# A change to a kernel

A Trainium2 kernel in Tile for eight cores. Each change is traced through the code before it is run; then its result is given, and at the end why.

## The inputs

From the reference program:

~~~python
D_MODEL = 2048
BATCH = 1
SEQ = 256
DEPTH = 1
ATTN_HEADS = 8
HEAD_DIM = 128
ATTN_WIDTH = ATTN_HEADS * HEAD_DIM
CONV_WIDTH = D_MODEL // 2
CONV_K = 3
MOBA_BLOCK = 256
MOBA_TOP_K = 3
QUERY_CHUNK = 64
D_FF = 4 * D_MODEL
PLE_DIM = 256
RMS_EPS = 1e-6
IN_SIZES = (ATTN_WIDTH, ATTN_WIDTH, ATTN_WIDTH, CONV_WIDTH, CONV_WIDTH, CONV_WIDTH, D_MODEL, D_MODEL)
IN_COLS = sum(IN_SIZES)
kernel_name = 'hybrid_moba_shortconv_block'
_drawn_inputs = setup_float32
def setup_float32(seed: int = 0) -> dict:
    key = jax.random.key(0)
    ks = jax.random.split(key, 16)
    f32 = jnp.float32
    def nrm(k, shape, scale):
        return jax.random.normal(k, shape, f32) * scale
    def gain(k, shape):
        return 1.0 + 0.05 * jax.random.normal(k, shape, f32)
    return {
        'x': nrm(ks[0], (BATCH, SEQ, D_MODEL), 1.0),
        'p': nrm(ks[1], (DEPTH, BATCH, SEQ, PLE_DIM), 1.0),
        'g_mix': gain(ks[2], (DEPTH, D_MODEL)),
        'w_in': nrm(ks[3], (DEPTH, D_MODEL, IN_COLS), D_MODEL ** -0.5),
        'g_q': gain(ks[4], (DEPTH, HEAD_DIM)),
        'g_k': gain(ks[5], (DEPTH, HEAD_DIM)),
        'w_conv': nrm(ks[6], (DEPTH, CONV_K, CONV_WIDTH), CONV_K ** -0.5),
        'w_attn_out': nrm(ks[7], (DEPTH, ATTN_WIDTH, D_MODEL), ATTN_WIDTH ** -0.5),
        'w_conv_out': nrm(ks[8], (DEPTH, CONV_WIDTH, D_MODEL), CONV_WIDTH ** -0.5),
        'w_o': nrm(ks[9], (DEPTH, D_MODEL, D_MODEL), D_MODEL ** -0.5),
        'g_mlp': gain(ks[10], (DEPTH, D_MODEL)),
        'w_up': nrm(ks[11], (DEPTH, D_MODEL, D_FF), D_MODEL ** -0.5),
        'w_down': nrm(ks[12], (DEPTH, D_FF, D_MODEL), D_FF ** -0.5),
        'g_ple': gain(ks[13], (DEPTH, D_MODEL)),
        'w_ple_gate': nrm(ks[14], (DEPTH, D_MODEL, D_MODEL), D_MODEL ** -0.5),
        'w_ple_proj': nrm(ks[15], (DEPTH, PLE_DIM, D_MODEL), PLE_DIM ** -0.5),
    }
def setup_float32(seed=0):
    import zlib
    import numpy as np
    out = dict(_drawn_inputs(seed))
    spreads = {}
    factors = {'g_q': 8.0, 'g_k': 8.0, 'g_ple': 23.076}
    for name, (base, spread) in spreads.items():
        noise = np.random.default_rng([zlib.crc32(name.encode()), seed]).standard_normal(out[name].shape)
        drawn = base * np.exp(spread * noise) if base else spread * noise
        out[name] = __import__('jax').numpy.asarray(drawn.astype(out[name].dtype))
    for name, factor in factors.items():
        out[name] = (out[name] * factor).astype(out[name].dtype)
    return out
def setup_inputs():
    return {k: jnp.asarray(v).astype(jnp.bfloat16) for k, v in setup_float32(0).items()}
~~~

## The kernel

This version passes the check below.

~~~python
import concourse.bass as bass
from concourse import mybir
BF = mybir.dt.bfloat16
F32 = mybir.dt.float32
ALU = mybir.AluOpType
ACTF = mybir.ActivationFunctionType
AX = mybir.AxisListType
G = [list(range(8))]
A8 = ("core_a", "core_b", "hbm")
EPS = 1e-6
NEG = -1e30
DEPTH = 3
def input_shard_spec():
    return {
        "w_attn_out": (None, None, A8),
        "w_conv_out": (None, None, A8),
        "w_o": (None, None, A8),
        "w_up": (None, None, A8),
        "w_down": (None, A8, None),
        "w_ple_gate": (None, None, A8),
        "w_ple_proj": (None, None, A8),
        "g_mlp": (None, A8),
        "g_ple": (None, A8),
    }
def kernel(tc, ins, outs):
    nc = tc.nc
    out = outs[0]
    pid = nc.sync.partition_id()
    V, S, P, T = nc.vector, nc.scalar, nc.gpsimd, nc.tensor
    SYNC = mybir.DependencyInfo(mybir.DependencyClass.Sync, mybir.DependencyReason.DATA)
    with tc.sbuf_pool(name="w", bufs=1) as wp, tc.sbuf_pool(name="ar", bufs=1) as ar, tc.sbuf_pool(name="sb", bufs=1) as sb, tc.psum_pool(name="ps", bufs=6) as ps, tc.psum_pool(name="pt", bufs=2) as pt:
        uid = [0]
        def tl(shape, dt=F32, pool=sb, tag=None):
            uid[0] += 1
            kw = {"tag": tag} if tag else {}
            return pool.tile(shape, dt, name=f"t{uid[0]}", **kw)
        def at_(off, shape, dt=F32):
            uid[0] += 1
            return ar.tile(shape, dt, name=f"a{uid[0]}", offset=off)
        def mmp(shape, dt=F32):
            uid[0] += 1
            return ps.tile(shape, dt, name=f"m{uid[0]}", tag="mm")
        def smp(shape, dt=F32):
            uid[0] += 1
            return pt.tile(shape, dt, name=f"s{uid[0]}", tag="sm")
        half = (nc.gpsimd.partition_id() // 2) * 256
        idf = tl([128, 128])
        P.memset(idf[:], 0.0)
        P.affine_select(out=idf[:], in_=idf[:], compare_op=ALU.not_equal, fill=1.0, base=0, pattern=[[-1, 128]], channel_multiplier=1)
        idb = tl([128, 128], BF)
        P.tensor_copy(out=idb[:], in_=idf[:])
        gr = tl([16, 128], BF)
        warm = tl([1, 1])
        V.memset(warm[:], 1.0)
        S.activation(out=warm[:], in_=warm[:], func=ACTF.Sqrt)
        S.dma_start(out=gr[:], in_=ins["g_mix"][0].rearrange("(k p) -> k p", p=128))
        gr2 = tl([12, 128], BF)
        P.dma_start(out=gr2[4:5, :], in_=ins["g_q"][:, :])
        P.dma_start(out=gr2[5:6, :], in_=ins["g_k"][:, :])
        P.dma_start(out=gr2[0:2, :], in_=ins["g_mlp"][0].rearrange("(k p) -> k p", p=128))
        P.dma_start(out=gr2[2:4, :], in_=ins["g_ple"][0].rearrange("(k p) -> k p", p=128))
        for j in range(2):
            P.dma_start(out=gr2[6 + 3 * j:9 + 3 * j, :], in_=ins["w_conv"][0, :, bass.ds(half + 128 * j, 128)])
        loads = []
        def load(dst, src, after=None):
            d = nc.sync.dma_start(out=dst, in_=src)
            if after is not None:
                tc.add_manual_dep(d.ins, after.ins.name, SYNC, reason="behind exchange")
            if len(loads) >= DEPTH:
                tc.add_manual_dep(d.ins, loads[-DEPTH].ins.name, SYNC, reason="pace")
            loads.append(d)
            return d
        xt = at_(40 * 1024, [128, 2, 2048], BF)
        xv = ins["x"][0].rearrange("(t p) c -> p t c", p=128)
        for q in range(4):
            nc.sync.dma_start(out=xt[:, :, 512 * q:512 * q + 512], in_=xv[:, :, 512 * q:512 * q + 512])
        epsc = tl([128, 1])
        P.memset(epsc[:], EPS)
        mhalf = tl([128, 1])
        P.memset(mhalf[:], -0.5)
        mask = tl([128, 256])
        P.memset(mask[:], 0.0)
        P.affine_select(out=mask[:, 128:256], in_=mask[:, 128:256], compare_op=ALU.is_ge, fill=NEG, base=0, pattern=[[-1, 128]], channel_multiplier=1)
        inv128 = tl([128, 128], BF)
        P.memset(inv128[:], 1.0 / 128)
        onec = tl([128, 2], BF)
        P.memset(onec[:], 1.0)
        wz = {}
        seg0 = (pid % 2) * 3072 + (pid // 2) * 256
        def load_z(nm, base, off, n=2):
            wz[nm] = at_(off * 1024, [128, 16, 256], BF)
            sv = ins["w_in"][0, :, bass.ds(base, 256)].rearrange("(k p) c -> p k c", p=128)
            m = 16 // n
            for i in range(n):
                load(wz[nm][:, m * i:m * i + m, :], sv[:, m * i:m * i + m, :])
        load_z("s1", seg0 + 1024, 8, 4)
        load_z("s0", seg0, 0)
        load_z("s2", seg0 + 2048, 16)
        load_z("ga", pid * 256 + 6144, 24)
        load_z("gc", pid * 256 + 8192, 32)
        wao = tl([128, 8, 256], BF, wp)
        load(wao[:], ins["w_attn_out"][0].rearrange("(k p) c -> p k c", p=128))
        wco = tl([128, 8, 256], BF, wp)
        load(wco[:], ins["w_conv_out"][0].rearrange("(k p) c -> p k c", p=128))
        wo = tl([128, 16, 256], BF, wp)
        def load_wo(i, after=None):
            load(wo[:, 8 * i:8 * i + 8, :], ins["w_o"][0, 1024 * i:1024 * i + 1024, :].rearrange("(k p) c -> p k c", p=128), after)
        load_wo(0)
        pn = tl([128, 2, 256], BF)
        load(pn[:], ins["p"][0, 0].rearrange("(t p) c -> p t c", p=128))
        wpp = tl([128, 2, 256], BF, wp)
        load(wpp[:], ins["w_ple_proj"][0].rearrange("(k p) c -> p k c", p=128))
        ENG = mybir.EngineType
        PEQ = tc.manual_schedule(engines={ENG.PE, ENG.Activation, ENG.DVE})
        PEQ.__enter__()
        hT = at_(48 * 1024, [128, 16, 256], BF)
        gT = tl([128, 28])
        tps = [mmp([128, 4, 256], BF) for _ in range(4)]
        def xpose(q):
            for k in range(4):
                for t in range(2):
                    T.transpose(tps[q][:, k, 128 * t:128 * t + 128], xt[:, t, 512 * q + 128 * k:512 * q + 128 * k + 128], idb[:])
        def xevac(q):
            if q != 2:
                V.tensor_tensor(out=hT[:, 4 * q:4 * q + 4, :], in0=tps[q][:], in1=gT[:, 4 * q:4 * q + 4].unsqueeze(2).to_broadcast([128, 4, 256]), op=ALU.mult)
            else:
                for k in range(4):
                    S.activation(out=hT[:, 4 * q + k, :], in_=tps[q][:, k, :], func=ACTF.Copy, scale=gT[:, 4 * q + k:4 * q + k + 1])
        ssx = tl([128, 2, 4])
        junk = tl([128, 512], BF)
        def xstat(q):
            for t in range(2):
                S.activation(out=junk[:], in_=xt[:, t, 512 * q:512 * q + 512], func=ACTF.Square, accum_out=ssx[:, t, q:q + 1])
        xpose(0)
        gps = smp([128, 16], BF)
        T.transpose(gps[:], gr[:], idb[0:16, 0:16])
        V.tensor_copy(out=gT[:, 0:16], in_=gps[:])
        xstat(0)
        xevac(0)
        xpose(1)
        xevac(1)
        xstat(1)
        xpose(2)
        xevac(2)
        xpose(3)
        xevac(3)
        xstat(2)
        xstat(3)
        ms = tl([128, 2])
        V.tensor_reduce(out=ms[:], in_=ssx[:], axis=AX.X, op=ALU.add)
        rstd = tl([128, 2])
        S.activation(out=rstd[:], in_=ms[:], func=ACTF.Sqrt, scale=1.0 / 2048, bias=epsc[:])
        V.reciprocal(out=rstd[:], in_=rstd[:])
        def bcast_rows(dst, col):
            rep = tl([128, 128], tag="rep")
            V.tensor_copy(out=rep[:], in_=col.to_broadcast([128, 128]))
            bp = smp([128, 128])
            T.matmul(bp[:], rep[:], idf[:], start=True, stop=True)
            V.tensor_copy(out=dst, in_=bp[:])
        def zseg(nm, n=2):
            p_ = mmp([128, 2, 256])
            m = 16 // n
            for q in range(n):
                for j in range(2):
                    for k in range(m * q, m * q + m):
                        T.matmul(p_[:, j, :], wz[nm][:, k, 128 * j:128 * j + 128], hT[:, k, :], start=(k == 0 and j == 0), stop=(k == 15 and j == 1))
            return p_
        z1 = zseg("s1", 4)
        gps2 = smp([128, 12], BF)
        T.transpose(gps2[:], gr2[:], idb[0:12, 0:12])
        rbc = tl([128, 256])
        for t in range(2):
            bcast_rows(rbc[:, 128 * t:128 * t + 128], rstd[:, t:t + 1])
        rbb = rbc[:].unsqueeze(1).to_broadcast([128, 2, 256])
        def evac(zp, off):
            raw = at_(off, [128, 2, 256])
            V.tensor_tensor(out=raw[:], in0=zp[:], in1=rbb, op=ALU.mult)
            sq = at_(off + 2048, [128, 2, 256], BF)
            S.activation(out=sq[:], in_=raw[:], func=ACTF.Square)
            return raw, sq
        def rownorm(sq):
            mp = smp([128, 4])
            for j in range(2):
                for t in range(2):
                    T.matmul(mp[:, 2 * j + t:2 * j + t + 1], sq[:, j, 128 * t:128 * t + 128], onec[:, 0:1], start=True, stop=True)
            r = tl([128, 4])
            S.activation(out=r[:], in_=mp[:], func=ACTF.Sqrt, scale=1.0 / 128, bias=epsc[:])
            V.reciprocal(out=r[:], in_=r[:])
            return r
        ccs, ksq = evac(z1, 56 * 1024)
        V.tensor_copy(out=gT[:, 16:28], in_=gps2[:])
        gqk = tl([128, 1])
        V.scalar_tensor_tensor(out=gqk[:], in0=gT[:, 20:21], scalar=128.0 ** -0.5, in1=gT[:, 21:22], op0=ALU.mult, op1=ALU.mult)
        z0 = mmp([128, 2, 256])
        for j in range(2):
            for k in range(16):
                T.matmul(z0[:, j, :], wz["s0"][:, k, 128 * j:128 * j + 128], hT[:, k, :], start=(k == 0), stop=(k == 15))
            if j == 0:
                rk = rownorm(ksq)
                rep4 = at_(59 * 1024, [128, 4, 128])
                V.tensor_copy(out=rep4[:], in_=rk[:].unsqueeze(2).to_broadcast([128, 4, 128]))
        kbp = mmp([128, 4, 128])
        for i in range(4):
            T.matmul(kbp[:, i, :], rep4[:, i, :], idf[:], start=True, stop=True)
        qn, qsq = evac(z0, 64 * 1024)
        kn = at_(61 * 1024, [128, 2, 256])
        V.scalar_tensor_tensor(out=kn[:].rearrange("p a b -> p (a b)"), in0=ccs[:].rearrange("p a b -> p (a b)"), scalar=gqk[:], in1=kbp[:].rearrange("p a b -> p (a b)"), op0=ALU.mult, op1=ALU.mult)
        sps = {}
        def scores(h):
            nk = 128 * (h + 1)
            sps[h] = mmp([128, 2, nk])
            for j in range(2):
                T.matmul(sps[h][:, j, :], qn[:, j, 128 * h:128 * h + 128], kn[:, j, 0:nk], start=True, stop=True)
        vp = mmp([128, 2, 256])
        vn = tl([128, 2, 256], BF)
        for t in range(2):
            if t == 1:
                rq = rownorm(qsq)
                S.activation(out=warm[:], in_=warm[:], func=ACTF.Exp)
                scores(0)
            for k in range(16):
                T.matmul(vp[:, t, :], hT[:, k, 128 * t:128 * t + 128], wz["s2"][:, k, :], start=(k == 0), stop=(k == 15))
            S.activation(out=vn[:, t, :], in_=vp[:, t, :], func=ACTF.Copy, scale=rstd[:, t:t + 1])
        scores(1)
        PEQ.__exit__(None, None, None)
        PEQ = tc.manual_schedule(engines={ENG.PE, ENG.SP})
        PEQ.__enter__()
        r1 = [tl([128, 8, 256], BF) for _ in range(2)]
        r2 = [tl([128, 8, 256], BF) for _ in range(2)]
        r3 = [tl([128, 8, 256], BF) for _ in range(2)]
        r3s = [tl([128, 8, 1]) for _ in range(2)]
        r4 = [[tl([128, 8, 128], BF) for _ in range(2)] for _ in range(2)]
        r5 = [[tl([128, 8, 128], BF) for _ in range(2)] for _ in range(2)]
        r5s = [tl([128, 8, 1]) for _ in range(2)]
        r6 = [tl([128, 8, 256], BF) for _ in range(2)]
        shared = [*r1, *r2, *r3, *r3s, *r4[0], *r4[1], *r5[0], *r5[1], *r5s, *r6]
        with tc.collective(replica_groups=G, shared_outs=[b[:] for b in shared], sems=len(shared)) as cx:
            slot = {id(b): s for b, s in zip(shared, cx.sems)}
            def gather(dst, src):
                inc = cx.remote_dma_broadcast_einops(dst[:], src, remote_sem=slot[id(dst)], repeat="R p f -> S p R f")
                cx.wait_inc(slot[id(dst)], inc, acquire=[dst[:]])
            def a2a(dst, src):
                inc = cx.remote_dma_broadcast_einops(dst[:], src, remote_sem=slot[id(dst)], rearrange="R p S f -> S p R f")
                cx.wait_inc(slot[id(dst)], inc, acquire=[dst[:]])
            ta = at_(12 * 1024, [128, 2, 256])
            tg = {"ga": ta, "gc": at_(14 * 1024, [128, 2, 256])}
            gpt = {}
            def gates(h, nm, js=(0, 1)):
                hs = slice(128 * h, 128 * h + 128)
                if 0 in js:
                    gpt[nm] = mmp([128, 2, 128])
                gp = gpt[nm]
                for j in js:
                    for k in range(16):
                        T.matmul(gp[:, j, :], wz[nm][:, k, 128 * j:128 * j + 128], hT[:, k, hs], start=(k == 0), stop=(k == 15))
                if 1 in js:
                    gz = tl([128, 2, 128], tag="gz")
                    V.tensor_tensor(out=gz[:], in0=gp[:], in1=rbc[:, hs].unsqueeze(1).to_broadcast([128, 2, 128]), op=ALU.mult)
                    S.activation(out=tg[nm][:, :, hs], in_=gz[:], func=ACTF.Tanh, scale=0.5)
            cand = [tl([128, 2, 256], BF) for _ in range(2)]
            vpid = nc.vector.partition_id()
            par = vpid % 2
            sms, pTs_ = {}, {}
            def softmax(h):
                nk = 128 * (h + 1)
                sm = at_(8192 + 1024 * h, [128, 2, nk])
                for j in range(2):
                    V.scalar_tensor_tensor(out=sm[:, j, :], in0=sps[h][:, j, :], scalar=rq[:, 2 * j + h:2 * j + h + 1], in1=mask[:, 256 - nk:256], op0=ALU.mult, op1=ALU.add)
                nm_ = tl([128, 2])
                V.tensor_reduce(out=nm_[:], in_=sm[:], axis=AX.X, op=ALU.max, negate=True)
                ls = tl([128, 2])
                for j in range(2):
                    S.activation(out=sm[:, j, :], in_=sm[:, j, :], func=ACTF.Exp, bias=nm_[:, j:j + 1], accum_out=ls[:, j:j + 1])
                rl = tl([128, 2])
                V.reciprocal(out=rl[:], in_=ls[:])
                pb = at_(6144 + 512 * h, [128, 2, nk], BF)
                for j in range(2):
                    V.tensor_scalar(out=pb[:, j, :], in0=sm[:, j, :], scalar1=rl[:, j:j + 1], scalar2=None, op0=ALU.mult)
                sms[h] = pb
            def ptrans(h):
                nk = 128 * (h + 1)
                tp = mmp([128, 2, nk], BF)
                for j in range(2):
                    for i in range(h + 1):
                        T.transpose(tp[:, j, 128 * i:128 * i + 128], sms[h][:, j, 128 * i:128 * i + 128], idb[:])
                pT = at_(4608 + 512 * h, [128, 2, nk], BF)
                V.tensor_copy(out=pT[:], in_=tp[:])
                pTs_[h] = pT
            def pv(h):
                ov = mmp([128, 256])
                for j in range(2):
                    for i in range(h + 1):
                        T.matmul(ov[:, 128 * j:128 * j + 128], vn[:, i, 128 * j:128 * j + 128], pTs_[h][:, j, 128 * i:128 * i + 128], start=(i == 0), stop=(i == h))
                S.activation(out=cand[h][:, 0], in_=ov[:], func=ACTF.Copy)
            def pay(h):
                pay = tl([128, 256], BF)
                d = V.tensor_copy(out=pay[:], in_=cand[h][:, bass.ds(par, 1)].rearrange("p a b -> p (a b)"))
                gather(r1[h], pay[:])
                return d
            u = at_(0, [128, 2, 258])
            cy = at_(2560, [128, 2, 256])
            def conv_in():
                xTp = smp([128, 2, 256], BF)
                for j in range(2):
                    for t in range(2):
                        T.transpose(xTp[:, j, 128 * t:128 * t + 128], vn[:, t, 128 * j:128 * j + 128], idb[:])
                P.memset(u[:, :, 0:2], 0.0)
                V.tensor_tensor(out=u[:, :, 2:258], in0=xTp[:], in1=ccs[:], op=ALU.mult)
            def conv(h):
                hs = slice(128 * h, 128 * h + 128)
                for j in range(2):
                    V.tensor_scalar(out=cy[:, j, hs], in0=u[:, j, 128 * h:128 * h + 128], scalar1=gT[:, 22 + 3 * j:23 + 3 * j], scalar2=None, op0=ALU.mult)
                    for i in (1, 2):
                        V.scalar_tensor_tensor(out=cy[:, j, hs], in0=u[:, j, 128 * h + i:128 * h + i + 128], scalar=gT[:, 22 + 3 * j + i:23 + 3 * j + i], in1=cy[:, j, hs], op0=ALU.mult, op1=ALU.add)
                V.tensor_tensor(out=cand[h][:, 1].rearrange("p (a b) -> p a b", a=2), in0=qn[:, :, hs], in1=cy[:, :, hs], op=ALU.mult)
            wup, wdn = [], []
            def load_up(i, q, after=None):
                if q == 0:
                    wup.append(tl([128, 16, 256], BF, wp) if i < 3 else at_(56 * 1024, [128, 16, 256], BF))
                load(wup[i][:, 8 * q:8 * q + 8, :], ins["w_up"][0, 1024 * q:1024 * q + 1024, 256 * i:256 * i + 256].rearrange("(k p) c -> p k c", p=128), after)
            def load_down(i):
                wdn.append(tl([128, 2048], BF, wp) if i < 3 else at_((0, 4, 32, 36, 64)[i - 3] * 1024, [128, 2048], BF))
                load(wdn[i][:], ins["w_down"][0, 128 * i:128 * i + 128, :])
            def outproj(h):
                hs = slice(128 * h, 128 * h + 128)
                parts = []
                for i, (w, nm) in enumerate(((wao, "ga"), (wco, "gc"))):
                    yp = mmp([128, 2, 128])
                    for j in range(2):
                        for k in range(8):
                            T.matmul(yp[:, j, :], w[:, k, 128 * j:128 * j + 128], r1[h][:, 2 * (k // 2) + i, 128 * (k % 2):128 * (k % 2) + 128], start=(k == 0), stop=(k == 7))
                    m = tl([128, 2, 128], tag="m" + nm)
                    V.scalar_tensor_tensor(out=m[:], in0=tg[nm][:, :, hs], scalar=1.0, in1=yp[:], op0=ALU.add, op1=ALU.mult)
                    parts.append(m)
                mg = tl([128, 2, 128], BF)
                d = V.tensor_tensor(out=mg[:], in0=parts[0][:], in1=parts[1][:], op=ALU.add)
                gather(r2[h], mg[:].rearrange("p a b -> p (a b)"))
                return d
            xo = tl([128, 2, 256], BF)
            xoT = tl([128, 2, 256])
            pph = tl([128, 2, 256])
            def own_x():
                V.tensor_copy(out=xo[:], in_=xt[:, :, bass.ds(vpid * 256, 256)])
                xop = smp([128, 2, 256], BF)
                for j in range(2):
                    for t in range(2):
                        T.transpose(xop[:, j, 128 * t:128 * t + 128], xo[:, t, 128 * j:128 * j + 128], idb[:])
                V.tensor_copy(out=xoT[:], in_=xop[:])
            def pproj():
                pTp = smp([128, 2, 256], BF)
                for j in range(2):
                    for t in range(2):
                        T.transpose(pTp[:, j, 128 * t:128 * t + 128], pn[:, t, 128 * j:128 * j + 128], idb[:])
                pTs = tl([128, 2, 256], BF)
                V.tensor_copy(out=pTs[:], in_=pTp[:])
                def mm():
                    for t in range(2):
                        pp = smp([128, 256])
                        for k in range(2):
                            T.matmul(pp[:], pTs[:, k, 128 * t:128 * t + 128], wpp[:, k, :], start=(k == 0), stop=(k == 1))
                        S.activation(out=pph[:, t, :], in_=pp[:], func=ACTF.Copy, scale=0.5)
                return mm
            r1T = at_(20 * 1024, [128, 2, 256])
            r1g = at_(22 * 1024, [128, 2, 256])
            def oproj(h):
                hs = slice(128 * h, 128 * h + 128)
                rp = mmp([128, 2, 128])
                for j in range(2):
                    for k in range(16):
                        T.matmul(rp[:, j, :], wo[:, k, 128 * j:128 * j + 128], r2[h][:, k // 2, 128 * (k % 2):128 * (k % 2) + 128], start=(k == 0), stop=(k == 15))
                V.scalar_tensor_tensor(out=r1T[:, :, hs], in0=rp[:], scalar=0.5, in1=xoT[:, :, hs], op0=ALU.mult, op1=ALU.add)
                h2 = tl([128, 2, 128], BF)
                d = V.tensor_tensor(out=h2[:], in0=r1T[:, :, hs], in1=gT[:, 16:18].unsqueeze(2).to_broadcast([128, 2, 128]), op=ALU.mult)
                gather(r3[h], h2[:].rearrange("p a b -> p (a b)"))
                V.tensor_tensor(out=r1g[:, :, hs], in0=r1T[:, :, hs], in1=gT[:, 18:20].unsqueeze(2).to_broadcast([128, 2, 128]), op=ALU.mult)
                sq = tl([128, 2, 128], BF)
                S.activation(out=sq[:], in_=r1T[:, :, hs], func=ACTF.Square)
                return d, sq
            def sums1(h, sq):
                sp = smp([128, 1])
                for j in range(2):
                    T.matmul(sp[:], sq[:, j, :], onec[:, 0:1], start=(j == 0), stop=(j == 1))
                ss = tl([128, 1])
                V.tensor_copy(out=ss[:], in_=sp[:])
                gather(r3s[h], ss[:])
            uT = [at_((16 + 2 * i) * 1024, [128, 8, 128], BF) for i in range(2)]
            r1bc = [tl([128, 128]) for _ in range(2)]
            r1rep = {}
            def rms1(h):
                s_ = tl([128, 1])
                V.tensor_reduce(out=s_[:], in_=r3s[h][:].rearrange("p a b -> p (a b)"), axis=AX.X, op=ALU.add)
                V.tensor_scalar(out=s_[:], in0=s_[:], scalar1=1.0 / 2048, scalar2=EPS, op0=ALU.mult, op1=ALU.add)
                i_ = tl([128, 1])
                V.reciprocal(out=i_[:], in_=s_[:])
                r1rep[h] = tl([128, 128])
                V.tensor_copy(out=r1rep[h][:], in_=i_[:].to_broadcast([128, 128]))
            def rms1_mm(h):
                bp = smp([128, 128])
                T.matmul(bp[:], r1rep[h][:], idf[:], start=True, stop=True)
                V.tensor_copy(out=r1bc[h][:], in_=bp[:])
            def up(h, f):
                p_ = mmp([128, 128])
                for k in range(16):
                    T.matmul(p_[:], wup[f // 2][:, k, 128 * (f % 2):128 * (f % 2) + 128], r3[h][:, k // 2, 128 * (k % 2):128 * (k % 2) + 128], start=(k == 0), stop=(k == 15))
                rl = tl([128, 128], tag="relu%d" % (f % 2))
                S.activation(out=rl[:], in_=p_[:], func=ACTF.Relu)
                V.tensor_tensor(out=uT[h][:, f, :], in0=rl[:], in1=rl[:], op=ALU.mult)
            def scale_a2a(h, j, tiles):
                sd = at_((48 + 4 * h + 2 * j) * 1024, [128, 8, 128], BF)
                for g in range(2):
                    V.tensor_tensor(out=sd[:, 4 * g:4 * g + 4, :], in0=tiles[g][:], in1=r1bc[h][:].unsqueeze(1).to_broadcast([128, 4, 128]), op=ALU.mult)
                a2a(r4[h][j], sd[:])
            def down0():
                ts = [[mmp([128, 4, 128]) for _ in range(2)] for _ in range(2)]
                for f in range(8):
                    for j in range(2):
                        for g in range(2):
                            for i in range(4):
                                c = 2 * (4 * g + i) + j
                                T.matmul(ts[j][g][:, i, :], wdn[f][:, 128 * c:128 * c + 128], uT[0][:, f, :], start=(f == 0 and i == 0), stop=(f == 7 and i == 3))
                for j in range(2):
                    scale_a2a(0, j, ts[j])
            q0 = [at_((10 + i) * 1024, [128, 256]) for i in range(2)]
            r2T = at_(8 * 1024, [128, 2, 256])
            ssp, gps_ = {}, {}
            def reduce2(h, j):
                hs = slice(128 * h, 128 * h + 128)
                ap_ = mmp([128, 128])
                for r in range(8):
                    T.matmul(ap_[:], idb[:], r4[h][j][:, r, :], start=(r == 0), stop=(r == 7))
                h3 = tl([128, 128], BF)
                V.scalar_tensor_tensor(out=h3[:], in0=ap_[:], scalar=gT[:, 18 + j:19 + j], in1=r1g[:, j, hs], op0=ALU.mult, op1=ALU.add)
                gather(r5[h][j], h3[:])
                V.tensor_tensor(out=r2T[:, j, hs], in0=ap_[:], in1=r1T[:, j, hs], op=ALU.add)
                sq = tl([128, 128], BF)
                S.activation(out=sq[:], in_=r2T[:, j, hs], func=ACTF.Square)
                return sq
            def sums2(h, sqs):
                sp = smp([128, 1])
                for j in range(2):
                    T.matmul(sp[:], sqs[j][:], onec[:, 0:1], start=(j == 0), stop=(j == 1))
                ss = tl([128, 1])
                V.tensor_copy(out=ss[:], in_=sp[:])
                gather(r5s[h], ss[:])
            def base2(h):
                hs = slice(128 * h, 128 * h + 128)
                qp = smp([128, 256])
                for j in range(2):
                    T.transpose(qp[:, 128 * j:128 * j + 128], r2T[:, j, hs], idf[:])
                V.tensor_tensor(out=q0[h][:], in0=qp[:], in1=pph[:, h, :], op=ALU.add)
            def rms2(h):
                s_ = tl([128, 1])
                V.tensor_reduce(out=s_[:], in_=r5s[h][:].rearrange("p a b -> p (a b)"), axis=AX.X, op=ALU.add)
                V.tensor_scalar(out=s_[:], in0=s_[:], scalar1=4.0 / 2048, scalar2=4 * EPS, op0=ALU.mult, op1=ALU.add)
                i_ = tl([128, 1])
                P.tensor_tensor(out=i_[:], in0=s_[:], in1=mhalf[:, 0:1], op=ALU.pow)
                return i_
            def gate_mm(h, j):
                if j == 0:
                    gps_[h] = mmp([128, 256])
                for r in range(8):
                    T.matmul(gps_[h][:], r5[h][j][:, r, :], wg[:, 2 * r + j, :], start=(j == 0 and r == 0), stop=(j == 1 and r == 7))
            def finish(h, i_):
                t_ = tl([128, 256], tag="gt")
                S.activation(out=t_[:], in_=gps_[h][:], func=ACTF.Tanh, scale=i_[:, 0:1])
                V.tensor_tensor(out=t_[:], in0=t_[:], in1=pph[:, h, :], op=ALU.mult)
                o_ = tl([128, 256], BF)
                V.tensor_tensor(out=o_[:], in0=t_[:], in1=q0[h][:], op=ALU.add)
                gather(r6[h], o_[:])
                nc.sync.dma_start(out=out[0, 128 * h:128 * h + 128, :], in_=r6[h][:].rearrange("p a b -> p (a b)"))
            def down1(j):
                ts = [mmp([128, 4, 128]) for _ in range(2)]
                for g in range(2):
                    for i in range(4):
                        c = 2 * (4 * g + i) + j
                        for f in range(8):
                            T.matmul(ts[g][:, i, :], wdn[f][:, 128 * c:128 * c + 128], uT[1][:, f, :], start=(f == 0), stop=(f == 7))
                scale_a2a(1, j, ts)
            softmax(0)
            gates(0, "ga")
            conv_in()
            conv(0)
            softmax(1)
            gates(0, "gc", (0,))
            ptrans(0)
            gates(0, "gc", (1,))
            pv(0)
            p0 = pay(0)
            conv(1)
            own_x()
            gates(1, "ga", (0,))
            ptrans(1)
            ppm = pproj()
            gates(1, "ga", (1,))
            pv(1)
            p1 = pay(1)
            ppm()
            load_wo(1, p0)
            load_up(0, 0, p1)
            m0 = outproj(0)
            gates(1, "gc")
            load_up(0, 1, m0)
            d0, s0 = oproj(0)
            m1 = outproj(1)
            load_up(1, 0, d0)
            load_up(1, 1, m1)
            for f in range(2):
                up(0, f)
            d1, s1 = oproj(1)
            load_up(2, 0, d1)
            load_up(2, 1)
            load_up(3, 0)
            load_up(3, 1)
            for f in range(8):
                load_down(f)
            wg = at_(24 * 1024, [128, 16, 256], BF)
            for i in range(2):
                load(wg[:, 8 * i:8 * i + 8, :], ins["w_ple_gate"][0, 1024 * i:1024 * i + 1024, :].rearrange("(k p) c -> p k c", p=128))
            sums1(0, s0)
            for f in range(2, 4):
                up(0, f)
            sums1(1, s1)
            for f in range(4):
                up(1, f)
            rms1(0)
            rms1(1)
            for c in (2, 3):
                for h in range(2):
                    for f in (2 * c, 2 * c + 1):
                        up(h, f)
            rms1_mm(0)
            rms1_mm(1)
            down0()
            down1(0)
            sq = [reduce2(0, j) for j in range(2)]
            down1(1)
            sums2(0, sq)
            base2(0)
            sq = [reduce2(1, 0)]
            gate_mm(0, 0)
            gate_mm(0, 1)
            sq.append(reduce2(1, 1))
            gate_mm(1, 0)
            sums2(1, sq)
            base2(1)
            i0 = rms2(0)
            finish(0, i0)
            gate_mm(1, 1)
            i1 = rms2(1)
            finish(1, i1)
            PEQ.__exit__(None, None, None)
~~~

## The check

Each version is built for the chip and then run in the instruction-level simulator with its race detector on. The run must end, and the outputs must be finite and agree with the reference within bounds. A version can fail by a data race, a semaphore race, a deadlock, NaN or inf, wrong values, a read of memory that it has not written, or a refusal by the build. The simulator fills memory that was never written with NaN and refuses most reads of bytes that still belong to an earlier tile. Tile gives a tile its slot at its first write; tiles of one tag take their slots in the order in which the code first writes them, while other ready work may be reordered; a deadlock over slots is found when the kernel is built.

## Change 1, to the kernel above

~~~diff
--- before.py
+++ after.py
@@ -52,6 +52,8 @@
         gr = tl([16, 128], BF)
         warm = tl([1, 1])
         V.memset(warm[:], 1.0)
+        dm = tl([128, 512], BF)
+        V.memset(dm[:], 0.0)
         S.activation(out=warm[:], in_=warm[:], func=ACTF.Sqrt)
         S.dma_start(out=gr[:], in_=ins["g_mix"][0].rearrange("(k p) -> k p", p=128))
         gr2 = tl([12, 128], BF)
@@ -131,6 +133,9 @@
         def xstat(q):
             for t in range(2):
                 S.activation(out=junk[:], in_=xt[:, t, 512 * q:512 * q + 512], func=ACTF.Square, accum_out=ssx[:, t, q:q + 1])
+        wps = mmp([128, 512])
+        for _ in range(4):
+            T.matmul(wps[:], dm[:, 0:128], dm[:], start=True, stop=True)
         xpose(0)
         gps = smp([128, 16], BF)
         T.transpose(gps[:], gr[:], idb[0:16, 0:16])
@@ -192,10 +197,11 @@
         gqk = tl([128, 1])
         V.scalar_tensor_tensor(out=gqk[:], in0=gT[:, 20:21], scalar=128.0 ** -0.5, in1=gT[:, 21:22], op0=ALU.mult, op1=ALU.mult)
         z0 = mmp([128, 2, 256])
-        for j in range(2):
-            for k in range(16):
-                T.matmul(z0[:, j, :], wz["s0"][:, k, 128 * j:128 * j + 128], hT[:, k, :], start=(k == 0), stop=(k == 15))
-            if j == 0:
+        for q in range(2):
+            for j in range(2):
+                for k in range(8 * q, 8 * q + 8):
+                    T.matmul(z0[:, j, :], wz["s0"][:, k, 128 * j:128 * j + 128], hT[:, k, :], start=(k == 0 and j == 0), stop=(k == 15 and j == 1))
+            if q == 0:
                 rk = rownorm(ksq)
                 rep4 = at_(59 * 1024, [128, 4, 128])
                 V.tensor_copy(out=rep4[:], in_=rk[:].unsqueeze(2).to_broadcast([128, 4, 128]))
@@ -213,17 +219,41 @@
                 T.matmul(sps[h][:, j, :], qn[:, j, 128 * h:128 * h + 128], kn[:, j, 0:nk], start=True, stop=True)
         vp = mmp([128, 2, 256])
         vn = tl([128, 2, 256], BF)
-        for t in range(2):
-            if t == 1:
+        for q in range(2):
+            for t in range(2):
+                for k in range(8 * q, 8 * q + 8):
+                    T.matmul(vp[:, t, :], hT[:, k, 128 * t:128 * t + 128], wz["s2"][:, k, :], start=(k == 0 and t == 0), stop=(k == 15 and t == 1))
+            if q == 0:
                 rq = rownorm(qsq)
                 S.activation(out=warm[:], in_=warm[:], func=ACTF.Exp)
                 scores(0)
-            for k in range(16):
-                T.matmul(vp[:, t, :], hT[:, k, 128 * t:128 * t + 128], wz["s2"][:, k, :], start=(k == 0), stop=(k == 15))
+        sms, lss, pTs_ = {}, {}, {}
+        def smax_a(h):
+            nk = 128 * (h + 1)
+            sm = at_(8192 + 1024 * h, [128, 2, nk])
+            for j in range(2):
+                V.scalar_tensor_tensor(out=sm[:, j, :], in0=sps[h][:, j, :], scalar=rq[:, 2 * j + h:2 * j + h + 1], in1=mask[:, 256 - nk:256], op0=ALU.mult, op1=ALU.add)
+            nm_ = tl([128, 2])
+            V.tensor_reduce(out=nm_[:], in_=sm[:], axis=AX.X, op=ALU.max, negate=True)
+            ls = tl([128, 2])
+            for j in range(2):
+                S.activation(out=sm[:, j, :], in_=sm[:, j, :], func=ACTF.Exp, bias=nm_[:, j:j + 1], accum_out=ls[:, j:j + 1])
+            sms[h], lss[h] = sm, ls
+        def smax_b(h):
+            nk = 128 * (h + 1)
+            rl = tl([128, 2])
+            V.reciprocal(out=rl[:], in_=lss[h][:])
+            pb = at_(6144 + 512 * h, [128, 2, nk], BF)
+            for j in range(2):
+                S.activation(out=pb[:, j, :], in_=sms[h][:, j, :], func=ACTF.Copy, scale=rl[:, j:j + 1])
+            sms[h] = pb
+        smax_a(0)
+        for t in range(2):
             S.activation(out=vn[:, t, :], in_=vp[:, t, :], func=ACTF.Copy, scale=rstd[:, t:t + 1])
         scores(1)
+        smax_b(0)
         PEQ.__exit__(None, None, None)
-        PEQ = tc.manual_schedule(engines={ENG.PE, ENG.SP})
+        PEQ = tc.manual_schedule()
         PEQ.__enter__()
         r1 = [tl([128, 8, 256], BF) for _ in range(2)]
         r2 = [tl([128, 8, 256], BF) for _ in range(2)]
@@ -260,23 +290,6 @@
             cand = [tl([128, 2, 256], BF) for _ in range(2)]
             vpid = nc.vector.partition_id()
             par = vpid % 2
-            sms, pTs_ = {}, {}
-            def softmax(h):
-                nk = 128 * (h + 1)
-                sm = at_(8192 + 1024 * h, [128, 2, nk])
-                for j in range(2):
-                    V.scalar_tensor_tensor(out=sm[:, j, :], in0=sps[h][:, j, :], scalar=rq[:, 2 * j + h:2 * j + h + 1], in1=mask[:, 256 - nk:256], op0=ALU.mult, op1=ALU.add)
-                nm_ = tl([128, 2])
-                V.tensor_reduce(out=nm_[:], in_=sm[:], axis=AX.X, op=ALU.max, negate=True)
-                ls = tl([128, 2])
-                for j in range(2):
-                    S.activation(out=sm[:, j, :], in_=sm[:, j, :], func=ACTF.Exp, bias=nm_[:, j:j + 1], accum_out=ls[:, j:j + 1])
-                rl = tl([128, 2])
-                V.reciprocal(out=rl[:], in_=ls[:])
-                pb = at_(6144 + 512 * h, [128, 2, nk], BF)
-                for j in range(2):
-                    V.tensor_scalar(out=pb[:, j, :], in0=sm[:, j, :], scalar1=rl[:, j:j + 1], scalar2=None, op0=ALU.mult)
-                sms[h] = pb
             def ptrans(h):
                 nk = 128 * (h + 1)
                 tp = mmp([128, 2, nk], BF)
@@ -284,7 +297,7 @@
                     for i in range(h + 1):
                         T.transpose(tp[:, j, 128 * i:128 * i + 128], sms[h][:, j, 128 * i:128 * i + 128], idb[:])
                 pT = at_(4608 + 512 * h, [128, 2, nk], BF)
-                V.tensor_copy(out=pT[:], in_=tp[:])
+                S.activation(out=pT[:], in_=tp[:], func=ACTF.Copy)
                 pTs_[h] = pT
             def pv(h):
                 ov = mmp([128, 256])
@@ -308,10 +321,12 @@
                 V.tensor_tensor(out=u[:, :, 2:258], in0=xTp[:], in1=ccs[:], op=ALU.mult)
             def conv(h):
                 hs = slice(128 * h, 128 * h + 128)
-                for j in range(2):
-                    V.tensor_scalar(out=cy[:, j, hs], in0=u[:, j, 128 * h:128 * h + 128], scalar1=gT[:, 22 + 3 * j:23 + 3 * j], scalar2=None, op0=ALU.mult)
+                for j, E in ((1, P), (0, V)):
+                    E.tensor_scalar(out=cy[:, j, hs], in0=u[:, j, 128 * h:128 * h + 128], scalar1=gT[:, 22 + 3 * j:23 + 3 * j], scalar2=None, op0=ALU.mult)
                     for i in (1, 2):
-                        V.scalar_tensor_tensor(out=cy[:, j, hs], in0=u[:, j, 128 * h + i:128 * h + i + 128], scalar=gT[:, 22 + 3 * j + i:23 + 3 * j + i], in1=cy[:, j, hs], op0=ALU.mult, op1=ALU.add)
+                        E.scalar_tensor_tensor(out=cy[:, j, hs], in0=u[:, j, 128 * h + i:128 * h + i + 128], scalar=gT[:, 22 + 3 * j + i:23 + 3 * j + i], in1=cy[:, j, hs], op0=ALU.mult, op1=ALU.add)
+            def conv_out(h):
+                hs = slice(128 * h, 128 * h + 128)
                 V.tensor_tensor(out=cand[h][:, 1].rearrange("p (a b) -> p a b", a=2), in0=qn[:, :, hs], in1=cy[:, :, hs], op=ALU.mult)
             wup, wdn = [], []
             def load_up(i, q, after=None):
@@ -468,44 +483,54 @@
                 V.tensor_tensor(out=o_[:], in0=t_[:], in1=q0[h][:], op=ALU.add)
                 gather(r6[h], o_[:])
                 nc.sync.dma_start(out=out[0, 128 * h:128 * h + 128, :], in_=r6[h][:].rearrange("p a b -> p (a b)"))
-            def down1(j):
-                ts = [mmp([128, 4, 128]) for _ in range(2)]
-                for g in range(2):
-                    for i in range(4):
-                        c = 2 * (4 * g + i) + j
-                        for f in range(8):
-                            T.matmul(ts[g][:, i, :], wdn[f][:, 128 * c:128 * c + 128], uT[1][:, f, :], start=(f == 0), stop=(f == 7))
-                scale_a2a(1, j, ts)
-            softmax(0)
-            gates(0, "ga")
+            d1t = {}
+            def down1(j, g):
+                t_ = mmp([128, 4, 128])
+                for i in range(4):
+                    c = 2 * (4 * g + i) + j
+                    for f in range(8):
+                        T.matmul(t_[:, i, :], wdn[f][:, 128 * c:128 * c + 128], uT[1][:, f, :], start=(f == 0), stop=(f == 7))
+                d1t[j, g] = t_
+            def scale1(j, g):
+                if g == 0:
+                    d1t[j] = at_((52 + 2 * j) * 1024, [128, 8, 128], BF)
+                V.tensor_tensor(out=d1t[j][:, 4 * g:4 * g + 4, :], in0=d1t[j, g][:], in1=r1bc[1][:].unsqueeze(1).to_broadcast([128, 4, 128]), op=ALU.mult)
+                if g == 1:
+                    a2a(r4[1][j], d1t[j][:])
+            gates(0, "ga", (0,))
             conv_in()
+            smax_a(1)
+            ptrans(0)
             conv(0)
-            softmax(1)
+            gates(0, "ga", (1,))
+            pv(0)
+            conv_out(0)
+            smax_b(1)
+            p0 = pay(0)
             gates(0, "gc", (0,))
-            ptrans(0)
+            ptrans(1)
+            own_x()
+            conv(1)
             gates(0, "gc", (1,))
-            pv(0)
-            p0 = pay(0)
-            conv(1)
-            own_x()
-            gates(1, "ga", (0,))
-            ptrans(1)
+            pv(1)
+            conv_out(1)
+            p1 = pay(1)
             ppm = pproj()
-            gates(1, "ga", (1,))
-            pv(1)
-            p1 = pay(1)
-            ppm()
             load_wo(1, p0)
             load_up(0, 0, p1)
+            gates(1, "ga", (0,))
             m0 = outproj(0)
+            gates(1, "ga", (1,))
             gates(1, "gc")
             load_up(0, 1, m0)
             d0, s0 = oproj(0)
             m1 = outproj(1)
-            load_up(1, 0, d0)
+            ppm()
+            load_up(1, 0, m0)
             load_up(1, 1, m1)
-            for f in range(2):
-                up(0, f)
+            up(0, 0)
+            sums1(0, s0)
+            up(0, 1)
             d1, s1 = oproj(1)
             load_up(2, 0, d1)
             load_up(2, 1)
@@ -516,10 +541,9 @@
             wg = at_(24 * 1024, [128, 16, 256], BF)
             for i in range(2):
                 load(wg[:, 8 * i:8 * i + 8, :], ins["w_ple_gate"][0, 1024 * i:1024 * i + 1024, :].rearrange("(k p) c -> p k c", p=128))
-            sums1(0, s0)
-            for f in range(2, 4):
-                up(0, f)
+            up(0, 2)
             sums1(1, s1)
+            up(0, 3)
             for f in range(4):
                 up(1, f)
             rms1(0)
@@ -528,23 +552,28 @@
                 for h in range(2):
                     for f in (2 * c, 2 * c + 1):
                         up(h, f)
-            rms1_mm(0)
-            rms1_mm(1)
+                rms1_mm(c - 2)
             down0()
-            down1(0)
+            down1(0, 0)
+            scale1(0, 0)
+            down1(0, 1)
+            scale1(0, 1)
             sq = [reduce2(0, j) for j in range(2)]
-            down1(1)
+            down1(1, 0)
             sums2(0, sq)
             base2(0)
-            sq = [reduce2(1, 0)]
+            scale1(1, 0)
+            sq1 = [reduce2(1, 0)]
+            down1(1, 1)
+            scale1(1, 1)
             gate_mm(0, 0)
             gate_mm(0, 1)
-            sq.append(reduce2(1, 1))
-            gate_mm(1, 0)
-            sums2(1, sq)
-            base2(1)
+            sq1.append(reduce2(1, 1))
             i0 = rms2(0)
             finish(0, i0)
+            gate_mm(1, 0)
+            sums2(1, sq1)
+            base2(1)
             gate_mm(1, 1)
             i1 = rms2(1)
             finish(1, i1)
~~~

### Trace

1. The hunks, in the diff's order.
 - `dm` [128,512] bf16 with a DVE memset.
 - `wps`, tag "mm", with four matmuls.
 - `z0` order becomes q, j, k with one `start`.
 - `vp` likewise. `softmax` splits into `smax_a`/`smax_b`, with the (0) calls in the first segment and the `pb` scaling on ACT.
 - The second `manual_schedule()` names no engines.
 - The old `softmax` is gone, and `pT` evacuates on ACT.
 - `conv` puts j=1 on GpSimd, and `conv_out` becomes its own function.
 - `down1(j)` splits into `down1(j, g)` and `scale1(j, g)`.
 - The call order is new, and `load_up(1, 0, ...)` follows `m0`.

2. `wps`: does it read unwritten bytes or hold a slot? `V.memset(dm[:], 0.0)` writes all 512 columns first. The output is 512 fp32, one bank. Nothing reads `wps`, so it is done after its fourth matmul. First writes under "mm" run wps, tps0 to tps3, z1: six tiles for six slots. z0 comes seventh and needs only wps or tps0 done, and both have finished by then in program order. No cycle arises.

3. Space: `dm` adds 1024 B. wp: wao 4096 + wco 4096 + wo 8192 + wpp 1024 + three wup 24576 + three wdn 12288 = 54272. ar ends at 68 KiB = 69632. sb: r1, r2, r3, r6 take 32768 and r4, r5 take 16384. Constants and early tiles take about 6300, small columns about 1000, the remaining tiles about 23600, and `dm` 1024, giving about 81000. The total is near 205000 against about 208 KiB, so about 8000 B remain.

4. z0 bits. Tile [128,2,256] fp32 is exactly 2 KiB. q=0, j=0, k=0 has `start`. The Trainium skill's PSUM page says that this clears the bits of the whole bank, so j=1, k=0 without `start` finds clear bits and overwrites. At q=1, k=8..15 adds to both halves, since their bits are set and no second `start` follows. The last, k=15 j=1, has `stop`. Does anything between touch this bank? `rownorm(ksq)` writes an "sm" tile, another bank. Each k occurs once per j, so the sum is complete.

5. vp has the same pattern, with t in place of j. The middle work is `rownorm(qsq)` (sm), the Exp warm-up and `scores(0)` (its own tile). `scores(0)` needs qn and kn, both written before the loop. `vn` copies stand after both q trips, so no partial sum is read. Live "mm" tiles are at most vp, sps0, sps1 plus z0 and kbp awaiting release by earlier-coded readers: five.

6. `smax_a(0)` writes `sm` at 8192..9216, over s1's weights, whose last reader is z1. `smax_b(0)` writes 6144..6656, over s0's weights, whose last reader is z0. For h=1: sm is 9216..11264 and pb 6656..7680. pT is 4608..5120 and 5120..6144, u is 0..2064 and cy 2560..4608, with no overlap. Does `ptrans` take the right tile? `sms[h] = pb` is set in `smax_b`, which precedes `ptrans(0)` and, for h=1, `ptrans(1)`. `rl` comes from `lss[h]`, filled by both Exp accumulations. ACT reads a [128,1] scale, the form the `vn` copies already use.

7. Can program order on every engine make a cycle? Data and slots make none if every data producer precedes its consumer in code and every tile's readers precede the tile that takes its slot. Manual deps point back: `load_wo(1, p0)` after `p0`, `load_up(0, 0, p1)` after `p1`, `load_up(1, 0, m0)` and `load_up(1, 1, m1)` after both, and paces go to earlier loads. Each gather traces its send before its wait, and all cores run the same order, so no wait precedes a peer's send that it needs. How the collective places its instructions on queues is not printed.

8. "mm" occupancy in the second part. At `ptrans(0)`: sps1 (read by `smax_a(1)` just before), gpt["ga"], tp. At `ptrans(1)`: gpt["gc"], tp. At `outproj(0)`: gpt["ga"] open, two yp. At `down0`: four. Around `down1(1, 0)`: one open, then ap_ after `scale1(1, 0)`. At `reduce2(1, 1)`: gps_[0] and ap_. Never above six. The other "sm" tiles are each evacuated before the next but one; gps2 lies beside one bp at a time, which two slots hold.

9. GpSimd in `conv`: do its operands avoid PSUM? u, cy and gT are SBUF, and `xTp` in PSUM is read only by `V.tensor_tensor`. Both operations are elementwise within a partition, so no core reads another core's partitions. u's columns 0:2 come from `P.memset` and 2:258 from DVE. Tile orders the crossing accesses by tracking them. `conv_out(h)` reads cy after both engines' writes in code, and `cand[h][:, 1]` is written before `pay(h)`. conv(1)'s cy columns differ from conv_out(0)'s. Whether `scalar_tensor_tensor` is accepted on GpSimd, the Trainium skill does not say, so this stays as a residual risk.

10. `scale1`: the dict keys `d1t[0]` and `d1t[0, 0]` are distinct. g=0 makes the tile at 52 or 54 KiB and fills rows 0..3; g=1 fills 4..7 and then sends. hT under it was last read by `gates(1, "gc")`. `reduce2(1, 0)` follows `scale1(0, 1)`, and `reduce2(1, 1)` follows `scale1(1, 1)`. `rms1_mm(c - 2)` takes 0 and 1, before `down0`, so r1bc is written in time.

11. Moved pieces. `ppm()` writes pph before `base2(0)`. `sums1(0, s0)` follows `oproj(0)`, and `rms1(0)` follows both sums. `wg` is loaded before `gate_mm`. wdn[3], wdn[4] over u, cy, pT, pb, and wdn[7] over qn, follow `conv_out(1)` and `pv(1)`. wup[3] at 56 KiB follows the last ccs read in `conv_in`. `finish(0, i0)` follows both `gate_mm(0, j)` calls and `base2(0)`.

12. No fault was followed to a failure. The riskiest new access is z0's and vp's second half written without `start`. The whole-bank clear by `start=(k == 0 and j == 0)` (and the t form) on the first matmul closes it. Next is GpSimd's share of cy, ordered by the read in `conv_out`. The forecast is a pass, with the build's acceptance of the GpSimd operation and the unseen scheduling of the collective as the remaining doubts.

Verdict before the run: it passes the check (chance of passing: 82 in 100).

### Result

The version was refused by the build.

~~~text
ValueError: I-504: Engine Pool is invalid for TensorScalarPtr instruction. Must be DVE. A scalar_tensor_tensor runs only on the Vector engine (DVE), and the compiler refuses the program. Use nc.vector.scalar_tensor_tensor
~~~

## Trying a fix

Step 9 left this doubt open. The I-504 message refuses Pool for `TensorScalarPtr`: the `E.scalar_tensor_tensor` in `conv`, with `E` as `P` for j=1. Tap products and sums must become GpSimd `tensor_tensor` calls on a broadcast gT column. That also avoids a pointer scalar in Pool's first tap.

~~~diff
--- before.py
+++ after.py
@@ -322,8 +322,16 @@
             def conv(h):
                 hs = slice(128 * h, 128 * h + 128)
-                for j, E in ((1, P), (0, V)):
-                    E.tensor_scalar(out=cy[:, j, hs], in0=u[:, j, 128 * h:128 * h + 128], scalar1=gT[:, 22 + 3 * j:23 + 3 * j], scalar2=None, op0=ALU.mult)
-                    for i in (1, 2):
-                        E.scalar_tensor_tensor(out=cy[:, j, hs], in0=u[:, j, 128 * h + i:128 * h + i + 128], scalar=gT[:, 22 + 3 * j + i:23 + 3 * j + i], in1=cy[:, j, hs], op0=ALU.mult, op1=ALU.add)
+                for i in range(3):
+                    tap = gT[:, 25 + i:26 + i].to_broadcast([128, 128])
+                    dst = cy[:, 1, hs]
+                    if i > 0:
+                        ct = tl([128, 128], tag="ct")
+                        dst = ct[:]
+                    P.tensor_tensor(out=dst, in0=u[:, 1, 128 * h + i:128 * h + i + 128], in1=tap, op=ALU.mult)
+                    if i > 0:
+                        P.tensor_tensor(out=cy[:, 1, hs], in0=cy[:, 1, hs], in1=ct[:], op=ALU.add)
+                V.tensor_scalar(out=cy[:, 0, hs], in0=u[:, 0, 128 * h:128 * h + 128], scalar1=gT[:, 22:23], scalar2=None, op0=ALU.mult)
+                for i in (1, 2):
+                    V.scalar_tensor_tensor(out=cy[:, 0, hs], in0=u[:, 0, 128 * h + i:128 * h + i + 128], scalar=gT[:, 22 + i:23 + i], in1=cy[:, 0, hs], op0=ALU.mult, op1=ALU.add)
             def conv_out(h):
                 hs = slice(128 * h, 128 * h + 128)
~~~

GpSimd now runs only `tensor_tensor` in `conv`, a call that `rms2` already makes there, so the I-504 refusal should go. Columns 25 to 27 of gT are the j=1 taps. The one-slot tag `ct` adds 512 B against several thousand spare, and each product is read by the next Pool add before the slot is reused. The remaining risk is a fault that the refusal hid, most likely in ordering under `manual_schedule()` around the collective. Chance of passing: 77 in 100.

The patched version passed the check.

The run confirms that the refusal is gone and that the values and order hold in the simulator; the patched version was not run on a chip. The patch cures the fault, keeps `j` = 1 on GpSimd, and costs five Pool instructions per half instead of three, plus 512 B. The "must become" in the try's first paragraph is too strong: the message refuses only the `scalar_tensor_tensor`, so replacing the first tap's `E.tensor_scalar` was not shown to be needed.

## Why change 1 failed

The rule comes from the build's message: a `scalar_tensor_tensor` runs on the Vector engine only, so operands in SBUF do not make it legal on GpSimd. Before the change, every printed `scalar_tensor_tensor` was written with `V.`, those of `conv` for both values of `j` included, and that protected them.

On a chip. The build refuses this version, so no program exists and nothing reaches a chip.

The trace in hindsight. Step 9 named the right doubt but did not settle it: it showed the operands to be in SBUF and called the access elementwise, and neither decides which engine has the instruction. The printed code gave a warning. Every `scalar_tensor_tensor` before the change goes through `V.`, while the compute calls given to `P` are `memset`, `affine_select`, `tensor_copy` and `tensor_tensor`. The change was the first to put this form on GpSimd, so the doubt deserved more weight than a chance of 82 leaves it.

Step 12 forecast a pass, which was wrong. It ranked the writes to z0 and vp as the riskiest new access, above the place that failed; the patched version passed with those writes as they were.

Step 3's total holds: about 8000 B remain. That is enough for the change and for the patch's 512 B.

To carry over. When a change moves an instruction from the Vector engine to GpSimd, check that this instruction form exists on that engine: `scalar_tensor_tensor` is accepted on DVE only, whatever its operands.
